# A change to a kernel

A Trainium2 kernel in raw Bass. Each change is traced through the code before it is run; then its result is given, and at the end why.

## The inputs

From the reference program:

~~~python
D_MODEL = 1024
BATCH = 1
SEQ = 256
DEPTH = 2
CHUNK = 64
Q_BLOCK = 128
HEAD_DIM = 64
ATTN_HEADS = D_MODEL // 128
CONV_GROUPS = D_MODEL // 256
HGRN_HEADS = D_MODEL // 256
CONV_WIDTH = 3
ATTN_W = ATTN_HEADS * HEAD_DIM
CONV_C = CONV_GROUPS * HEAD_DIM
HGRN_W = HGRN_HEADS * HEAD_DIM
D_MIX = ATTN_W + CONV_C + HGRN_W
IN_SIZES = (ATTN_W, ATTN_W, ATTN_W, ATTN_HEADS,
            CONV_C, CONV_C, CONV_C,
            HGRN_W, HGRN_W, HGRN_W, HGRN_W)
D_IN = sum(IN_SIZES)
IN_SPLITS = [int(v) for v in np.cumsum(IN_SIZES)[:-1]]
D_FF = (7 * D_MODEL) // 2
N_EXPERTS = 8
TOP_K = 2
N_DENSE = (DEPTH + 1) // 2
N_MOE = DEPTH // 2
EPS = 1e-6
FORGET_BIAS_MEAN = 3.0
MASK_VALUE = -1e30
MASK_LOG_DECAY = -1e4
TINY = 1e-30
GRID_W = 64
A_HEADS = 8
A_KV_HEADS = 2
A_GROUP = A_HEADS // A_KV_HEADS
A_HEAD_DIM = 64
AXIAL_THETA = 10000.0
B_HEADS = 8
B_QK_DIM = 32
B_V_DIM = 2 * B_QK_DIM
B_ROT_DIM = B_QK_DIM // 4
ROPE_THETA = 500000.0
C_HEADS = 8
C_Q_RANK = 384
def setup_inputs(seed=0):
    out = dict(first_inputs(seed))
    for name, value in second_inputs(seed + 1).items():
        if name != "x":
            out[name + "_2"] = value
    return out
def setup_inputs(seed=0):
    import zlib
    import numpy as np
    out = dict(_drawn_inputs(seed))
    spreads = {}
    factors = {'hgrn_lb_logits': 6.948,
     'moe_router_b': 4.407,
     'ln1_g_2': 6.103,
     'a_q_norm_2': 8.0,
     'a_k_norm_2': 8.0,
     'b_lambda_2': 5.302,
     'b_subln_2': 8.0,
     'c_q_norm_2': 8.0,
     'c_kv_norm_2': 8.0,
     'ln2_g_2': 3.248,
     'final_g_2': 2.739}
    for name, (base, spread) in spreads.items():
        noise = np.random.default_rng([zlib.crc32(name.encode()), seed]).standard_normal(out[name].shape)
        drawn = base * np.exp(spread * noise) if base else spread * noise
        out[name] = __import__('jax').numpy.asarray(drawn.astype(out[name].dtype))
    for name, factor in factors.items():
        out[name] = (out[name] * factor).astype(out[name].dtype)
    return out
~~~

## The kernel

This version passes the check below. Parts that the changes do not touch are left out, as marked.

~~~python
import itertools
from contextlib import ExitStack
import numpy as np
import concourse.bass as bass
from concourse import mybir
F32 = mybir.dt.float32
F32R = mybir.dt.float32r
ACT = mybir.ActivationFunctionType
ALU = mybir.AluOpType
AX = mybir.AxisListType.X
P = 128
S = 256
NT = S // P
D = 1024
DK = D // P
# ... lines 16 to 21 stand in the diff
RAW = 4
SPLIT = 3
LEAD = 2
EPS = 1e-6
TINY = 1e-30
LN_CUT = 2.0 ** -60
NEG = -1e30
LEVELS = 8
PB = 4
# ... lines 31 to 37 left out
QW = NOPE + ROT
MIX1 = 17
MIX2 = 37
U_FIRST = 2 * MIX1 + 3 * G1
# ... lines 42 to 46 left out
U_MOE = PER_G * NG
U_SECOND = U_FIRST + U_MOE
U_ALL = U_SECOND + 2 * (MIX2 + 2 * G2)
MOE_ORDER = [0, 1, 2, 3]
# ... lines 51 to 53 left out
V1 = dict(norm_mix=(0, 8), norm_ffn=(8, 16), mix_gain=(16, 24), qg=(24, 25), kg=(25, 26),
          conv=(26, 32), fbias=(32, 40), wf=(40, 104))
V1N = 104
V2 = dict(ln1=(0, 8), ln2=(8, 16), aq=(16, 17), ak=(17, 18), bsub=(18, 19), cq=(19, 22),
# ... lines 58 to 64 stand in the diff
        self.n = 0
    def next(self, k=1):
        self.n += k
        return self.n
class Counts:
    def __init__(self):
        self.of = {}
    def next(self, sem, k=1):
        return self.of.setdefault(sem.name, Count()).next(k)
# ... lines 74 to 82 stand in the diff
        self.then, self.layer, self.wide, self.half_tanh = then, layer, wide, half_tanh
def build(nc, io):
    ctx = ExitStack()
    with ctx:
        def sem(name):
            return ctx.enter_context(nc.semaphore(name))
# ... lines 89 to 101 left out
        flogit_done, flogit_taken, softplus_done, lsf_ready, dcum_done, decay_taken, decay_rest = (
            sem(n) for n in ("flogit_done", "flogit_taken", "softplus_done", "lsf_ready", "dcum_done",
                             "decay_taken", "decay_rest"))
        lb_shifted, lb_ready, rq_gated = sem("lb_shifted"), sem("lb_ready"), sem("rq_gated")
# ... lines 106 to 113 stand in the diff
        rk_turned, rk_ready, cum_done, cum_exped, decayed_ready = (
            sem(n) for n in ("rk_turned", "rk_ready", "cum_done", "cum_exped", "decayed_ready"))
        level_done, level_masked, level_added, cross_done, cross_taken, hgrn_done, hgrn_taken = (
# ... lines 117 to 149 left out
        top = (nc.sbuf_base + 63) // 64 * 64
        def at(name, shape, offset, dtype=F32):
            return nc.alloc_sbuf_tensor_at(name, shape, dtype, offset=offset)
        def rows(shape):
            n = 4
            for x in shape[1:]:
                n *= x
            return (n + 31) // 32 * 32
        class Region:
            def __init__(self, start):
                self.top = start
            def put(self, name, shape, dtype=F32):
                t = at(name, shape, self.top, dtype)
                self.top += rows(shape)
                return t
# ... lines 165 to 175 left out
        v2 = base.put("v2", [P, DEPTH, V2N])
        vx = base.put("vx", [P, 8 + 64 + 8 + 64])
        selT = base.put("selT", [16, DK, P], F32R)
        ident = base.put("ident", [P, P])
# ... lines 180 to 186 left out
        selw = base.put("selw", [P, DK, 16])
# ... lines 188 to 191 left out
        arena = base.top
        c1 = Region(arena)
        v1 = c1.put("v1", [P, DEPTH, V1N])
        PS = ctx.enter_context(nc.psum_tensor("PS", [P, 8, 512], F32))
        def banks(b, n):
            return PS[:, b:b + n, :].rearrange("p b c -> p (b c)")
        def pair(t, i):
            return t[:, 2 * i:2 * i + 2, :].rearrange("p t s -> p (t s)")
        def flat(t):
            return t[:].rearrange("p t s -> p (t s)")
# ... lines 202 to 211 stand in the diff
        yT = c1.put("yT", [P, DK, S])
        rgs = c1.put("rgs", [P, 2, S])
        rw = Region(c1.top)
# ... lines 215 to 221 left out
        rd = Region(rw.top)
# ... lines 223 to 227 left out
        r = Region(rd.top)
        uhi = [r.put("uhi1", [P, DK, S], F32R)]
        ulo = [r.put("ulo1", [P, DK, S], F32R)]
# ... lines 231 to 246 stand in the diff
        ke = rh.put("ke", [P, 2, LEVELS, P])
        kx = rh.put("kx", [P, 2, P])
        assert rh.top <= rd.top + (PB + 2) * rows([P, 4, S])
# ... lines 250 to 252 left out
        ry = Region(rw.top)
        yhi = ry.put("yhi", [P, DK, S], F32R)
        ylo = ry.put("ylo", [P, DK, S], F32R)
        rf = Region(c1.top)
# ... lines 257 to 344 left out
        def fox_heads(l):
            jobs = []
            for t in range(NT):
                for c in range(2):
                    def head(i, c=c):
                        return 4 * c + SLOT[i]
                    def operands(i, t=t, head=head):
                        h = head(i)
                        lo = HD * (h % 2)
                        return (qkT[lo:lo + HD, h // 2, t * P:(t + 1) * P],
# ... lines 355 to 362 stand in the diff
            return jobs
        def axial_heads():
            jobs = []
            for t in range(NT):
                for c in range(2):
                    def operands(i, t=t, c=c):
                        h, lo = 4 * (i // 2) + 2 * c + i % 2, HD * (i // 2)
                        return qa[lo:lo + HD, h % 4, t * P:(t + 1) * P], qa[lo:lo + HD, 4, :]
                    jobs.append(Heads(operands,
                                      value=lambda i, b: va[:, b, i // 2 * HD:(i // 2 + 1) * HD],
                                      place=lambda i: (HD * (i % 2), i // 2),
                                      dst=y2[:, c:4:2, t * P:(t + 1) * P]))
            return jobs
        def four_heads(t, c, operands, value, y_tiles, less=None):
            return Heads(lambda i: operands(4 * c + SLOT[i], t),
                         value=value and (lambda i, b: value(4 * c + SLOT[i], b)),
                         place=lambda i: (HD * (SLOT[i] % 2), SLOT[i] // 2),
                         dst=y2[:, y_tiles + 2 * c:y_tiles + 2 * c + 2, t * P:(t + 1) * P], less=less)
        def diff_heads():
            jobs = []
            for t in range(NT):
                for c in range(2):
                    for part in range(2):
                        def operands(h, t, part=part):
                            lo = HD * (h % 2) + 32 * part
                            return qkb[lo:lo + 32, h // 2, t * P:(t + 1) * P], qkb[lo:lo + 32, 4 + h // 2, :]
                        jobs.append(four_heads(
                            t, c, operands, (lambda h, b: vb[:, b, h * HD:(h + 1) * HD]) if part else None, 4,
                            less=nlam[:, 2:3] if part else None))
# ... lines 392 to 404 left out
        def sync_program(sp):
            def load(s):
                if s >= RAW:
                    sp.wait_ge(lo_ready, s - RAW + 1)
                if U_FIRST <= s < U_SECOND:
                    src = io["wm"][MOE_ORDER[s - U_FIRST]]
                else:
                    src = io["ws"][s if s < U_FIRST else s - U_MOE]
                sp.dma_start(raw[s % RAW][:], src).then_inc(raw_landed[s % RAW], 16)
            load(0)
            sp.dma_start(v1[:], io["v1"]).then_inc(v1_loaded, 16)
            for j in range(DK // 2):
                sp.dma_start(xT[:, 2 * j:2 * j + 2, :], io["xT"][:, 2 * j:2 * j + 2, :]).then_inc(x_loaded[j], 16)
            load(1)
# ... lines 419 to 425 stand in the diff
                load(s)
            sp.wait_ge(expert_added, 4 * NE)
            flag = sp.value_load(overflow[0:1, 0:1], min_val=0, max_val=1)
            with sp.If(flag > 0):
                for r in range(1, ROUNDS):
                    with sp.Fori(0, NE) as e:
                        for i in range(PER_G * GE):
                            n = (r - 1) * U_MOE + i
                            sp.wait_ge(over_used, e * (PER_G * GE) + (n + 1))
                            sp.dma_start(slow_raw[:], io["wm"][bass.ds(e * (PER_G * GE) + i, 1), :, :].rearrange(
                                "a p n -> p (a n)")).then_inc(over_landed, 16)
                sp.wait_ge(over_added, 4 * NE * (ROUNDS - 1))
            for name in TABLES2:
                sp.dma_start(tables[name][:], io[name]).then_inc(tables_loaded, 16)
            for s in range(U_SECOND + RAW, U_ALL):
                load(s)
            for j in range(DK // 2):
                sp.wait_ge(h_scaled, 4 * 4 + j + 1)
                sp.dma_start(io["out"][:, 2 * j:2 * j + 2, :], hT[:, 2 * j:2 * j + 2, :]).then_inc(stored, 16)
            sp.wait_ge(stored, 16 * (DK // 2))
        def scalar_program(act):
# ... lines 447 to 449 left out
            def after(sem, k=1):
                act.wait_ge(sem, C.next(sem, k))
# ... lines 452 to 454 left out
            def split_hi(s):
# ... lines 456 to 458 left out
                act.activation(whi[s % SPLIT][:], raw[s % RAW][:], ACT.Copy).then_inc(hi_ready, 1)
# ... lines 460 to 473 left out
            def split_x(i, j):
                gain = norm_gain(i)
                x_pair(i, j)
                dst, done = (hhi, h_hi) if i % 2 else (uhi[i // 4], u_hi)
# ... lines 478 to 484 left out
            def root(bank, columns=False):
                after(summed)
                if columns:
                    act.activation(rcol[:, 0:NT], PS[:, bank + 1, 0:NT], ACT.Sqrt, bias=epsc[:],
                                   scale=1.0 / D).then_inc(col_rooted, 1)
                act.activation(rstd[:], PS[:, bank, 0:S], ACT.Sqrt, bias=epsc[:], scale=1.0 / D).then_inc(rooted, 1)
            def split_normed():
                for j in range(DK // 2):
                    after(h_scaled)
                    act.activation(hhi[:, 2 * j:2 * j + 2, :], hT[:, 2 * j:2 * j + 2, :], ACT.Copy).then_inc(h_hi, 1)
            def out_of(bank, dst, scale=1.0, func=ACT.Copy, wide=None):
                act.wait_ge(unit_used, take())
                src = PS[:, bank, :] if wide is None else PS[:, bank, :].rearrange("p (t c) -> p t c", t=wide)
                act.activation(dst, src, func, scale=scale).then_inc(drained, 1)
# ... lines 499 to 505 left out
            def take_out(filled):
                if filled:
                    f, used = filled
                    act.wait_ge(unit_used, used)
                    src = PS[:, 7, :] if f.wide is None else PS[:, 7, :].rearrange("p (t c) -> p t c", t=f.wide)
                    if f.half_tanh is not None:
                        act.activation(f.half_tanh, src, ACT.Tanh, scale=0.5)
                    act.activation(f.dst, src, f.func, scale=f.scale).then_inc(drained, 1)
                    C.next(drained)
            def head_square(src, sq):
                act.activation(sq, src, ACT.Square).then_inc(hn_squared, 1)
            def head_root(bank, rows_, scale):
                after(hn_summed)
                act.activation(rs[0:rows_, :], PS[0:rows_, bank, 0:S], ACT.Sqrt, bias=epsc[0:rows_, :],
                               scale=scale).then_inc(hn_rooted, 1)
# ... lines 521 to 525 left out
            def attention(jobs, pbs, pts, fill_every=1, halves=(), early=None, behind=None):
                turned_before, mixed_before = C.now(turned), C.now(mixed)
                turns = list(itertools.accumulate(j.value is not None for j in jobs))
                k = 0
                for n in range(len(jobs) + 2):
# ... lines 531 to 535 left out
                    if n < len(jobs):
                        j, pb, b, w = jobs[n], pbs[n % PB], 2 * (n % 2), jobs[n].keys
                        sp = PS[:, b:b + 2, :].rearrange("p b (h k) -> p b h k", h=2)
                        m, z = stat[:, n % PB, 0:4], stat[:, n % PB, 4:8]
                        if n >= PB:
# ... lines 541 to 548 stand in the diff
                        after(mixed)
                        act.activation(jobs[n - 2].dst, PS[:, 6, 0:2 * P].rearrange("p (t q) -> p t q", t=2),
                                       ACT.Copy).then_inc(mixed_out, 1)
                        C.next(mixed_out)
                    if 1 <= n <= len(jobs) and jobs[n - 1].value:
                        kb = jobs[n - 1].keys // P
                        tp = banks(4, 2).rearrange("p (h b q) -> p h b q", h=4, b=NT)
                        after(turned)
                        if k >= 2:
                            act.wait_ge(mixed, mixed_before + k - 1)
                        act.activation(pts[k % 2][:, :, 0:kb, :], tp[:, :, 0:kb, :], ACT.Copy).then_inc(pt_ready, 1)
# ... lines 560 to 563 left out
            def first_mixer(l):
# ... lines 565 to 584 left out
                act.activation(flat(rk), PS[:, 4, :], ACT.Copy).then_inc(rk_ready, 1)
                cum_exp()
                out_of(7, pair(qkT, 0))
                z, a, e = (ft[:, i, :].rearrange("p (t h) -> p t h", t=NT) for i in range(3))
                after(flogit_taken)
                step(act.activation(a, z, ACT.Abs))
                step(act.activation(e, a, ACT.Exp, scale=-1.0))
                act.activation(a, e, ACT.Ln, bias=1.0).then_inc(softplus_done, 1)
# ... lines 593 to 601 stand in the diff
                out_of(7, vtok[:, :, 0:UC], wide=NT)
                cum_exp()
                head_root(5, 16, 1.0 / HD)
                C.next(hn_applied, 4)
# ... lines 606 to 608 left out
                act.activation(aX.rearrange("p (b s) -> p b s", b=2), PS[:, 0:2, 0:2 * P], ACT.Copy).then_inc(cross_taken, 1)
                out_of(6, flat(cb))
                after(hgrn_done)
                act.activation(pair(yT, 3), PS[:, 5, :], ACT.Copy).then_inc(hgrn_taken, 1)
# ... lines 613 to 620 left out
                def split_y(j):
                    act.activation(yhi[:, 2 * j:2 * j + 2, :], yT[:, 2 * j:2 * j + 2, :], ACT.Copy).then_inc(y_hi, 1)
                attention(fox_heads(l), pb1, pt1, behind=early_norm)
                act.wait_ge(mixed_out, C.now(mixed_out))
# ... lines 625 to 647 left out
            def out_to_router():
# ... lines 649 to 651 left out
                for j in range(DK // 2):
# ... lines 653 to 656 left out
                    act.activation(xg[:, 2 * j, :], xT[:, 2 * j, :], ACT.Copy, scale=gain(2 * j)).then_inc(gained_act, 1)
            def router():
                after(logits_done)
                act.activation(rs[0:NE, :], PS[0:NE, 0, 0:S], ACT.Copy).then_inc(logits_out, 1)
                after(summed)
                act.activation(rcol[:, 0:NT], PS[:, 1, 0:NT], ACT.Sqrt, bias=epsc[:], scale=1.0 / D).then_inc(col_rooted, 1)
# ... lines 663 to 667 left out
                act.activation(ex, ex, ACT.Exp).then_inc(logits_exped, 1)
                token_rows(1)
            def token_rows(t):
                act.activation(rows_hi_T[:, t, :], banks(4 + 2 * t, 2), ACT.Copy, scale=rcol[:, t:t + 1]).then_inc(rows_hi, 1)
            def cum_exp():
                after(cum_done)
                act.activation(qe[:].rearrange("p g l s -> p (g l s)"), banks(0, 4), ACT.Exp).then_inc(cum_exped, 1)
            def swiglu():
                def up(g):
# ... lines 677 to 684 left out
                    act.activation(ahi[i][:], sil[i][:].rearrange("p (t s) -> p t s", t=2), ACT.Copy).then_inc(ff_hi, 1)
# ... lines 686 to 691 left out
            def routed(r):
                for i in range(16):
                    es, k, b = slice(4 * (i // DK), 4 * (i // DK) + 4), i % DK, i % 4 * 2
                    after(gathered_hi)
                    act.activation(xghi[:, es, k, :], PS[:, b, :].rearrange("p (e s) -> p e s", e=4),
                                   ACT.Copy).then_inc(taken_act, 1)
                after(places_turned)
                act.activation(pm[:].rearrange("p e s -> p (e s)"), banks(0, 4), ACT.Copy).then_inc(places_taken, 1)
            def experts():
# ... lines 701 to 709 left out
                def down(n):
                    take()
                    used = take()
                    if n == NG - 1:
                        after(half_out)
                        act.activation(ohi[:, 0:512], PS[:, 0, :], ACT.Copy).then_inc(out_hi, 1)
                        act.wait_ge(unit_used, used)
                        act.activation(ohi[:, 512:], PS[:, 1, :], ACT.Copy).then_inc(out_hi, 1)
                    elif n % GE == GE - 1:
                        act.wait_ge(unit_used, used)
                        act.activation(ohi[:], banks(0, 2), ACT.Copy).then_inc(out_hi, 1)
                def turn():
                    after(moe_turned)
                    act.activation(mahi[:].rearrange("p f s -> p (f s)"), PS[:, 6, :], ACT.Copy).then_inc(moe_hi, 1)
# ... lines 724 to 729 left out
            def over_round(r):
# ... lines 731 to 733 left out
                with act.Fori(0, NE) as e:
                    act.activation(xshi[:].rearrange("p k s -> p (k s)"),
                                   xghi[:, bass.ds(e, 1), :, :].rearrange("p a k s -> p (a k s)").bitcast(F32),
                                   ACT.Copy).then_inc(over_tokens, 1)
                    act.activation(pms[:], pm[:, bass.ds(e, 1), :].rearrange("p a s -> p (a s)").bitcast(F32),
                                   ACT.Copy).then_inc(over_tokens, 1)
                    for g in range(GE):
# ... lines 741 to 744 left out
                        act.activation(mahi[:].rearrange("p f s -> p (f s)"), PS[:, 6, :], ACT.Copy).then_inc(over_hi, 1)
                    act.wait_ge(over_used, e * (PER_G * GE) + ((r - 1) * U_MOE + PER_G * GE + 1))
                    act.activation(ohi[:], banks(0, 2), ACT.Copy).then_inc(over_out_hi, 1)
                    act.wait_ge(over_added, e * 4 + ((r - 1) * NE * 4 + 4))
            def second_mixer(l):
# ... lines 750 to 756 left out
                act.activation(nlam[:, 0:2], nlam[:, 0:2], ACT.Exp).then_inc(lam_exped, 1)
# ... lines 758 to 765 left out
                act.activation(va[:].rearrange("p t c -> p (t c)"), PS[:, 4, 0:S], ACT.Copy).then_inc(va_ready, 1)
# ... lines 767 to 772 left out
                act.wait_ge(mixed_out, C.now(mixed_out))
# ... lines 774 to 788 left out
                for i in range(2):
                    act.wait_ge(unit_used, take())
                    act.activation(qc[0:NOPE, 4 * i:4 * i + 4, :],
                                   banks(2 * i, 2).rearrange("p (h s) -> p h s", s=S)[0:NOPE, :, :], ACT.Copy,
                                   scale=QW ** -0.5).then_inc(drained, 1)
# ... lines 794 to 808 left out
                for jj in range(2):
                    take()
                    for i in range(2):
                        after(merged)
                        act.activation(mhi[:, 4 * jj + 2 * i:4 * jj + 2 * i + 2, :],
                                       mg[:, 4 * jj + 2 * i:4 * jj + 2 * i + 2, :], ACT.Copy,
                                       scale=0.5).then_inc(merged_hi, 1)
                take()
                out_to_x(5 + 2 * l)
            def relu_ffn(l):
                def up(g):
# ... lines 820 to 824 left out
                    act.activation(bhi[i][:], rl[i][:].rearrange("p (t s) -> p t s", t=2), ACT.Copy).then_inc(ff_hi, 1)
# ... lines 826 to 862 left out
        def vector_program(dve):
# ... lines 864 to 866 left out
            def after(sem, k=1):
                dve.wait_ge(sem, C.next(sem, k))
# ... lines 869 to 880 left out
            def split_x(i, j):
                gain = norm_gain(i)
                hi, lo, taken, done = (hhi, hlo, h_hi, h_ready) if i % 2 else (uhi[i // 4], ulo[i // 4], u_hi, u_ready)
# ... lines 884 to 891 left out
            def presum_out():
                dve.tensor_tensor(hT[:, 0, :], hT[:, 0, :], hT[:, 1, :], ALU.add).then_inc(presummed, 1)
# ... lines 894 to 952 left out
            def rope(buf, nt, n, which, tmp):
# ... lines 954 to 962 left out
                dve.tensor_tensor(buf, buf, tmp, ALU.add).then_inc(rope_done, 1)
                C.next(rope_done)
            def rope_c(dst, src, turned_src, tmp, scale):
# ... lines 966 to 972 left out
                dve.tensor_tensor(dst, dst, tmp, ALU.add).then_inc(rope_done, 1)
                C.next(rope_done)
            def gate(n, jj, i, bank):
                dst = pair(mg, 2 * jj + i)
                dve.scalar_tensor_tensor(out=gs[i][:] if n else dst, in0=pair(sg, 4 * n + 2 * jj + i), scalar=1.0,
                                         in1=PS[:, bank, :], op0=ALU.add, op1=ALU.mult).then_inc(gated, 1)
# ... lines 979 to 986 left out
            def attention(jobs, pbs, fill_every=1, halves=(), early=None, behind=None):
                turned_before = C.now(turned)
                turns = list(itertools.accumulate(j.value is not None for j in jobs))
                C.next(turned, turns[-1])
                for n in range(len(jobs) + 2):
                    if n < len(jobs):
                        j, pb, b, w = jobs[n], pbs[n % PB], 2 * (n % 2), jobs[n].keys
# ... lines 994 to 1012 stand in the diff
                        used = take()
                    if early and n > len(jobs):
                        early()
                    if n < len(jobs):
                        after(exped)
                        step(dve.reciprocal(z, z))
                        for i in range(4):
                            ins = dve.tensor_scalar(pb[:, i, 0:w], pb[:, i, 0:w], z[:, i:i + 1], None, ALU.mult)
                        if j.less is not None:
                            step(ins)
                            first = pbs[(n - 1) % PB]
                            ins = dve.scalar_tensor_tensor(out=first[:], in0=pb[:], scalar=j.less, in1=first[:],
                                                           op0=ALU.mult, op1=ALU.add)
                        ins.then_inc(probs_ready, 1)
                        C.next(probs_ready)
                        if j.value is None:
                            dve.wait_ge(probs_ready, C.now(probs_ready))
# ... lines 1030 to 1037 left out
            def short_conv(l):
# ... lines 1039 to 1047 left out
                dve.tensor_tensor(pair(yT, 2), flat(cb), flat(cy), ALU.mult).then_inc(conv_ready, 1)
            def levels(t, vs):
                for v in vs:
                    b = v % 2 * 2
                    after(level_done)
                    mask = lmask[:, v, :].unsqueeze(1).unsqueeze(1).to_broadcast([P, 2, 2, P])
                    dst = aT[:, t, :] if v == 0 else am
# ... lines 1055 to 1058 left out
                    if v:
                        dve.tensor_tensor(aT[:, t, :], aT[:, t, :], am[:], ALU.add).then_inc(level_added, 1)
# ... lines 1061 to 1069 left out
            def first_mixer(l):
                take()
                inverse(True)
                normed(2 * l, True)
                used = take()
                dve.wait_ge(unit_used, used)
                scaled(7, flat(rq)).then_inc(rows_taken, 1)
# ... lines 1077 to 1082 stand in the diff
                after(z_sigmoid)
                if l:
                    over = lambda x: x[:].unsqueeze(1).to_broadcast([P, NT, S])
                    after(lb_ready)
                    step(dve.tensor_scalar(om[:], lb[:], -1.0, 1.0, ALU.mult, ALU.add))
                    step(dve.tensor_tensor(lf[:], lf[:], over(om), ALU.mult))
                    step(dve.tensor_tensor(lf[:], lf[:], over(lb), ALU.add))
# ... lines 1090 to 1096 left out
                dve.tensor_tensor(lf[:], lf[:], lf2[:], ALU.add).then_inc(decays_ready, 1)
# ... lines 1098 to 1101 left out
                fb = vec1(l, "fbias").unsqueeze(1).to_broadcast([P, NT, NH])
                after(flogit_done)
                dve.tensor_tensor(z, PS[:, 5, 0:NT * NH].rearrange("p (t h) -> p t h", t=NT), fb,
                                  ALU.add).then_inc(flogit_taken, 1)
                drain()
                levels(0, (0, 1, 2))
                after(softplus_done)
                dve.scalar_tensor_tensor(out=lsf[:], in0=z, scalar=0.0, in1=a, op0=ALU.min,
                                         op1=ALU.subtract).then_inc(lsf_ready, 1)
# ... lines 1111 to 1118 stand in the diff
                drain()
                dve.wait_ge(decayed_ready, C.now(decayed_ready))
                step(dve.tensor_copy(kx[:], ke[:, :, LEVELS - 1, :]))
# ... lines 1122 to 1162 left out
            def add_to_x(j):
                out = pair(xT, j)
                dve.tensor_tensor(out, out, PS[:, j, :], ALU.add).then_inc(x_added, 1)
# ... lines 1166 to 1245 left out
            def router():
# ... lines 1247 to 1257 left out
                dve.tensor_tensor(ex, lg, m.unsqueeze(2).to_broadcast([P, NT, NE]), ALU.subtract).then_inc(logits_less, 1)
# ... lines 1259 to 1273 left out
            def gating():
# ... lines 1275 to 1279 left out
                dve.tensor_tensor(ex, ex, m.unsqueeze(2).to_broadcast([P, NT, NE]), ALU.mult).then_inc(gates_ready, 1)
            def routed(r):
                sl = small[:, 416:432] if r else slots
                if r:
                    dve.tensor_scalar(sl, slots, float(-P * r), None, ALU.add).then_inc(slots_shifted, 1)
                    after(slots_shifted)
                def place(es):
# ... lines 1287 to 1507 left out
        def tensor_program(pe):
# ... lines 1509 to 1513 left out
            def after(sem, k=1):
                pe.wait_ge(sem, C.next(sem, k))
            def empty(b, n, sem):
                emptied[b:b + n] = [(sem, C.next(sem))] * n
            def claim(b, n=1):
                for sem, value in dict.fromkeys(x for x in emptied[b:b + n] if x):
                    pe.wait_ge(sem, value)
                emptied[b:b + n] = [None] * n
            def mm(out, a, b, start, stop):
                return pe.matmul(out, a, b, start=start, stop=stop, skip_group_check=True)
# ... lines 1524 to 1648 left out
            def attention(jobs, pbs, pts, fill_every=1, halves=(), behind=None):
                before = C.now(probs_ready)
                C.next(probs_ready, len(jobs))
                turns = weighs = 0
                for n in range(len(jobs) + 2):
                    if n < len(jobs):
                        j, b, w = jobs[n], 2 * (n % 2), jobs[n].keys
                        sp = PS[:, b:b + 2, :].rearrange("p b (h k) -> p b h k", h=2)
                        claim(b, 2)
                        for i in (0, 2, 1, 3):
# ... lines 1659 to 1673 stand in the diff
                        claim(6)
                        after(pt_ready)
                        low, high = (sorted((i for i in range(4) if j.place(i)[0] == lo), key=lambda i: j.place(i)[1])
                                     for lo in (0, HD))
                        for two in zip(low, high):
                            for b in range(j.keys // P):
                                for i in two:
                                    lo, col = j.place(i)
                                    ins = mm(PS[lo:lo + HD, 6, col * P:(col + 1) * P], j.value(i, b), pt[:, i, b, :],
                                             b == 0, b == j.keys // P - 1)
                        ins.then_inc(mixed, 1)
# ... lines 1685 to 1694 left out
                    if 1 <= n <= len(jobs) and jobs[n - 1].value:
# ... lines 1696 to 1699 left out
                        pe.wait_ge(probs_ready, before + n)
# ... lines 1701 to 1703 left out
                        ins.then_inc(turned, 1)
# ... lines 1705 to 1708 left out
            def forget_logits(l):
                wf = vec1(l, "wf").rearrange("p (k h) -> p k h", k=DK)
                claim(5)
                pe.wait_ge(h_scaled, C.now(h_scaled))
                for t in range(NT):
                    for k in range(DK):
                        ins = mm(PS[:, 5, t * NH:(t + 1) * NH], hT[:, k, t * P:(t + 1) * P], wf[:, k, :],
                                 k == 0, k == DK - 1)
# ... lines 1717 to 1732 stand in the diff
                after(decays_ready)
                kp = PS[:, 4, :].rearrange("p (g s) -> p g s", g=2)
                for g in range(2):
                    for t in range(NT):
                        ins = pe.transpose(kp[:, g, t * P:(t + 1) * P], rkt[:, t, g * P:(g + 1) * P], ident[:])
                ins.then_inc(rk_turned, 1)
                empty(4, 1, rk_ready)
            def decay_sums(t):
                claim(0, 4)
# ... lines 1742 to 1747 left out
            def levels(t, vs):
                for v in vs:
# ... lines 1750 to 1753 left out
                    for h in range(4):
                        lo, g = HD * (h % 2), h // 2
# ... lines 1756 to 1761 left out
            def across():
                claim(0, 2)
                for h in range(4):
                    lo, g = HD * (h % 2), h // 2
# ... lines 1766 to 1769 left out
            def recurrence_out():
# ... lines 1771 to 1773 left out
                for h in range(4):
                    lo = HD * (h % 2)
# ... lines 1776 to 2171 left out
            block.tensor(tensor_program)
def constants():
    f = np.float32
# ... lines 2175 to 2182 stand in the diff
        n = 1 << v
        mid = tt // (2 * n) * (2 * n) + n - 1
        m = np.where(tt > mid, (s > mid) & (s <= tt), (s > tt) & (s <= mid))
        bsum[:, :, v, :] = m[:, None, :]
        lmask[:, v, :] = (s // (2 * n) == tt // (2 * n)) & (s // n % 2 == 0) & (tt // n % 2 == 1)
    bsum[:, 0, LEVELS - 1, :] = s > tt
    bsum[:, 1, LEVELS - 1, :] = s <= tt
    lmask[:, LEVELS - 1, :] = s == tt
    c["bsum"], c["lmask"] = bsum.reshape(P, NT, -1), lmask
# ... lines 2192 to 2204 left out
    row, col = angles(pos // 64, 32, 10000.0), angles(pos % 64, 32, 10000.0)
    spans = dict(A=(P, [(a + o, g) for a in (0, 64) for o, g in ((0, row), (32, col))]),
                 B=(P, [(a, angles(pos, 8, 500000.0)) for a in range(0, P, 32)]),
                 C=(96, [(64, angles(pos, 32, 10000.0))]))
    for which, (n, sp) in spans.items():
        c["cos" + which], c["sin" + which], c["rot" + which] = rotary(n, sp)
    turn = c.pop("rotC").sum(0)[NOPE:QW, None]
    c["sinC"] = np.concatenate([c["sinC"], turn * c["sinC"][NOPE:QW]])
    sel_c = np.zeros((P, 5, 16), f)
    sel_c[:, 0:3, 0] = 1 / 384
# ... lines 2215 to 2221 stand in the diff
    selw = np.zeros((P, DK, 16), f)
    for k in range(DK):
        selw[np.arange(P), k, 2 * k + half] = 1
    c["selw"] = selw
    c["selT"] = np.ascontiguousarray(selw.transpose(2, 1, 0))
# ... lines 2227 to 2239 left out
def pack(inp):
# ... lines 2241 to 2264 left out
        both = [h * QW + d for h in range(NH) for d in [*range(QW), *range(QW - ROT // 2, QW), *range(NOPE, QW - ROT // 2)]]
# ... lines 2266 to 2279 left out
    two = lambda v: np.concatenate([v, v])[:, None]
# ... lines 2281 to 2288 left out
    v2 = []
# ... lines 2290 to 2302 left out
def kernel(**inputs):
# ... lines 2304 to 2307 left out
    io = {k: nc.dram_tensor(f"in_{k}", a.shape, F32, kind="ExternalInput").ap() for k, a in arrays.items()}
    io["out"] = nc.dram_tensor("out_T", (P, DK, S), F32, kind="ExternalOutput").ap()
# ... lines 2310 to 2313 left out
~~~

## The check

Each version is built for the chip and then run in the instruction-level simulator with its race detector on. The run must end, and the outputs must be finite and agree with the reference within bounds. A version can fail by a data race, a semaphore race, a deadlock, NaN or inf, wrong values, a read of memory that it has not written, or a refusal by the build. The simulator fills memory that was never written with NaN and refuses most reads of bytes that still belong to an earlier tile.

## Change 1, to the kernel above

~~~diff
--- before.py
+++ after.py
@@ -16,6 +16,8 @@
 DEPTH = 2
 HD = 64
 NH = 8
+LOW = 32
+ND = LOW + NH
 SLOT = [0, 2, 1, 3]
 UNIT = 2048
 UC = UNIT // DK
@@ -58,7 +60,7 @@
           ckv=(22, 24), lam=(24, 152), lam_init=(152, 153))
 V2N = 153
 LAMBDA_INIT = [0.8 - 0.6 * float(np.exp(-0.3 * l)) for l in range(DEPTH)]
-TABLES1 = ("tri", "cmask", "bsum", "lmask", "onehot", "lbw")
+TABLES1 = ("tri", "future", "bsum", "lmask", "onehot", "lbw")
 TABLES2 = ("cosA", "sinA", "rotA", "cosB", "sinB", "rotB", "cosC", "sinC", "selC", "selCT")
 class Count:
     def __init__(self):
@@ -74,9 +76,9 @@
     def now(self, sem):
         return self.of.setdefault(sem.name, Count()).n
 class Heads:
-    def __init__(self, pair, value, place, dst, keys=S, bias=None, decay=None, less=None):
+    def __init__(self, pair, value, place, dst, keys=S, decay=None, less=None):
         self.pair, self.value, self.place, self.dst = pair, value, place, dst
-        self.keys, self.bias, self.decay, self.less = keys, bias, decay, less
+        self.keys, self.decay, self.less = keys, decay, less
 class Projection:
     def __init__(self, dst, tokens=False, scale=1.0, func=ACT.Copy, then=None, layer=None, wide=None, half_tanh=None):
         self.dst, self.tokens, self.scale, self.func = dst, tokens, scale, func
@@ -106,8 +108,8 @@
         hn_squared, hn_summed, hn_rooted, hn_inverse, hn_spread, hn_applied = (
             sem(n) for n in ("hn_squared", "hn_summed", "hn_rooted", "hn_inverse", "hn_spread",
                              "hn_applied"))
-        scored, biased, max_ready, exped, probs_ready, turned, pt_ready, mixed, mixed_out = (
-            sem(n) for n in ("scored", "biased", "max_ready", "exped", "probs_ready", "turned", "pt_ready",
+        scored, max_ready, exped, probs_ready, turned, pt_ready, mixed, mixed_out = (
+            sem(n) for n in ("scored", "max_ready", "exped", "probs_ready", "turned", "pt_ready",
                              "mixed", "mixed_out"))
         conv_ready, z_sigmoid, f_clipped, f_logged, decays_ready = (
             sem(n) for n in ("conv_ready", "z_sigmoid", "f_clipped", "f_logged", "decays_ready"))
@@ -202,10 +204,11 @@
         iota = c1.put("iota", [P, P])
         at_moe = c1.top
         tri = c1.put("tri", [P, NT, S])
-        cmask = c1.put("cmask", [P, NT, S])
+        future = c1.put("future", [P, 2, P], F32R)
+        ident_r = c1.put("ident_r", [P, P], F32R)
         bsum = c1.put("bsum", [P, NT, LEVELS * P])
         lmask = c1.put("lmask", [P, LEVELS, P])
-        onehot = c1.put("onehot", [NH, NH, P], F32R)
+        onehot = c1.put("onehot", [ND, NH, P], F32R)
         lbw = c1.put("lbw", [P, DEPTH, S])
         lb = c1.put("lb", [P, S])
         om = c1.put("om", [P, S])
@@ -231,16 +234,15 @@
         ra = Region(rd.top)
         pb1 = [ra.put(f"pb1{i}", [P, 4, S]) for i in range(PB)]
         pt1 = [ra.put(f"pt1{i}", [P, 4, NT, P]) for i in range(2)]
-        r = Region(ra.top)
+        r = Region(ra.top - rows([P, P]))
         selT_in = r.put("selT_in", [16, DK, P])
-        onehot_in = r.put("onehot_in", [NH, NH, P])
+        onehot_in = r.put("onehot_in", [ND, NH, P])
+        future_in = r.put("future_in", [P, P])
         qkT = ra.put("qkT", [P, 8, S])
-        assert r.top <= ra.top
+        assert r.top <= ra.top, (r.top, ra.top)
         vtok = ra.put("vtok", [P, NT, 512])
-        nd_hi = ra.put("nd_hi", [NH, S], F32R)
-        nd_lo = ra.put("nd_lo", [NH, S], F32R)
+        nd = ra.put("nd", [ND, S], F32R)
         lsf = ra.put("lsf", [P, NT, NH])
-        dq = ra.put("dq", [P, NT, NH])
         ft = ra.put("ft", [P, 3, NT * NH])
         rh = Region(rd.top)
         qe = rh.put("qe", [P, 2, LEVELS, P])
@@ -355,8 +357,7 @@
                                 qkT[lo:lo + HD, 4 + h // 2, 0:(t + 1) * P])
                     jobs.append(Heads(
                         operands, keys=(t + 1) * P,
-                        decay=lambda i, nd, t=t, head=head: (onehot[:, head(i), :], nd[:, 0:(t + 1) * P]),
-                        bias=lambda i, t=t, head=head: (dq[:, t, head(i):head(i) + 1], cmask[:, t, 0:(t + 1) * P]),
+                        decay=lambda i, t=t, head=head: (onehot[:, head(i), :], nd[:, 0:(t + 1) * P]),
                         value=lambda i, b, head=head: vtok[:, b, head(i) * HD:(head(i) + 1) * HD],
                         place=lambda i: (HD * (SLOT[i] % 2), SLOT[i] // 2),
                         dst=yT[:, 2 * c:2 * c + 2, t * P:(t + 1) * P]))
@@ -419,7 +420,7 @@
             load(2)
             load(3)
             for name, t in (("selT", selT_in), ("onehot", onehot_in), ("lbw", lbw), ("ident", ident), ("bsum", bsum),
-                            ("lmask", lmask), ("selw", selw), ("tri", tri), ("cmask", cmask), ("v2", v2), ("vx", vx),
+                            ("lmask", lmask), ("selw", selw), ("tri", tri), ("future", future_in), ("v2", v2), ("vx", vx),
                             ("iota", iota)):
                 sp.dma_start(t[:], io[name]).then_inc(small_loaded, 16)
             for s in range(4, U_SECOND + RAW):
@@ -541,8 +542,7 @@
                             act.wait_ge(turned, turned_before + turns[n - PB + (jobs[n - PB].value is None)])
                         after(max_ready)
                         for i in range(4):
-                            src = pb[:, i, 0:w] if j.bias else sp[:, i // 2, i % 2, 0:w]
-                            ins = act.activation(pb[:, i, 0:w], src, ACT.Exp, bias=m[:, i:i + 1],
+                            ins = act.activation(pb[:, i, 0:w], sp[:, i // 2, i % 2, 0:w], ACT.Exp, bias=m[:, i:i + 1],
                                                  accum_out=z[:, i:i + 1])
                         ins.then_inc(exped, 1)
                     if n >= 2 and jobs[n - 2].value:
@@ -593,9 +593,7 @@
                 out_of(6, pair(qkT, 1))
                 out_of(7, pair(qkT, 2))
                 after(dcum_done)
-                act.activation(dq[:], PS[:, 5, 0:NT * NH].rearrange("p (t h) -> p t h", t=NT),
-                               ACT.Copy).then_inc(decay_taken, 1)
-                act.activation(nd_hi[:], PS[0:NH, 4, 0:S], ACT.Copy, scale=-1.0).then_inc(decay_taken, 1)
+                act.activation(nd[0:NH, :], PS[0:NH, 4, 0:S], ACT.Copy, scale=-1.0).then_inc(decay_taken, 1)
                 out_of(6, pair(qkT, 3))
                 act.wait_ge(drained, C.now(drained))
                 head_square(qkT[:], hT[:])
@@ -994,19 +992,8 @@
                         sp = PS[:, b:b + 2, :].rearrange("p b (h k) -> p b h k", h=2)
                         m, z = stat[:, n % PB, 0:4], stat[:, n % PB, 4:8]
                         after(scored)
-                        if j.bias:
-                            if n >= PB:
-                                dve.wait_ge(turned, turned_before + turns[n - PB])
-                            for i in range(4):
-                                col, mask = j.bias(i)
-                                ins = dve.scalar_tensor_tensor(out=pb[:, i, 0:w], in0=sp[:, i // 2, i % 2, 0:w],
-                                                               scalar=col, in1=mask, op0=ALU.add, op1=ALU.add)
-                            ins.then_inc(biased, 1)
-                            after(biased)
-                            dve.tensor_reduce(m, pb[:, :, 0:w], AX, ALU.max, negate=True).then_inc(max_ready, 1)
-                        else:
-                            dve.tensor_reduce(m.rearrange("p (b h) -> p b h", b=2), sp[:, :, :, 0:w], AX, ALU.max,
-                                              negate=True).then_inc(max_ready, 1)
+                        dve.tensor_reduce(m.rearrange("p (b h) -> p b h", b=2), sp[:, :, :, 0:w], AX, ALU.max,
+                                          negate=True).then_inc(max_ready, 1)
                     if n % fill_every == 0:
                         fill()
                     if n < len(halves) and halves[n][2] == 0:
@@ -1077,6 +1064,9 @@
                 if l == 0:
                     after(small_loaded, 16 * 12)
                     dve.tensor_copy(selT[:], selT_in[:])
+                    dve.tensor_copy(future[:], future_in[:].unsqueeze(1).to_broadcast([P, 2, P]))
+                    dve.tensor_copy(ident_r[:], ident[:])
+                    dve.memset(nd[:].bitcast(F32), 0.0)
                     dve.tensor_copy(onehot[:], onehot_in[:]).then_inc(selectors_cast, 1)
                     after(selectors_cast)
                     dve.tensor_tensor(lb[:], lbw[:, 1, :], lbw[:, 0, :], ALU.subtract).then_inc(lb_shifted, 1)
@@ -1111,8 +1101,9 @@
                 drain()
                 levels(0, (3, 4, 5))
                 drain()
-                after(decay_taken, 2)
-                dve.scalar_tensor_tensor(out=nd_lo[:], in0=PS[0:NH, 4, 0:S], scalar=-1.0, in1=nd_hi[:].bitcast(F32),
+                after(decay_taken)
+                dve.scalar_tensor_tensor(out=nd[LOW:ND, :], in0=PS[0:NH, 4, 0:S], scalar=-1.0,
+                                         in1=nd[0:NH, :].bitcast(F32),
                                          op0=ALU.mult, op1=ALU.subtract).then_inc(decay_rest, 1)
                 step(dve.tensor_scalar(qs1[:], vec1(l, "qg"), HD ** -0.5, None, ALU.mult))
                 levels(0, (6, 7))
@@ -1659,15 +1650,11 @@
                             ins = mm(sp[:, i // 2, i % 2, 0:w], *j.pair(i), i % 2 == 0, j.decay is None)
                         if j.decay:
                             for i in range(4):
-                                out = sp[:, i // 2, i % 2, 0:w]
-                                mm(out, *j.decay(i, nd_hi), False, False)
-                                ins = mm(out, *j.decay(i, nd_lo), False, True)
+                                mm(sp[:, i // 2, i % 2, 0:w], *j.decay(i), False, False)
+                            for i in range(2):
+                                ins = mm(sp[:, i, :, w - P:w], ident_r[:], future[:], False, True)
                         ins.then_inc(scored, 1)
-                        if j.bias:
-                            empty(b, 2, biased)
-                            C.next(exped)
-                        else:
-                            empty(b, 2, exped)
+                        empty(b, 2, exped)
                     if n >= 2 and jobs[n - 2].value:
                         j, pt = jobs[n - 2], pts[weighs % 2]
                         weighs += 1
@@ -1717,16 +1704,11 @@
                 ins.then_inc(flogit_done, 1)
                 empty(5, 1, flogit_taken)
             def forget_sums():
-                claim(4, 2)
+                claim(4)
                 after(lsf_ready)
-                for t in range(NT):
-                    for b in range(t + 1):
-                        mm(PS[:, 5, t * NH:(t + 1) * NH], tri[:, b, t * P:(t + 1) * P], lsf[:, b, :], b == 0, b == t)
                 for b in range(NT):
                     ins = mm(PS[0:NH, 4, 0:S], lsf[:, b, :], tri[:, b, :], b == 0, b == NT - 1)
                 ins.then_inc(dcum_done, 1)
-                empty(5, 1, decay_taken)
-                C.next(decay_taken)
                 empty(4, 1, decay_rest)
             def keys_turned():
                 claim(4)
@@ -2175,8 +2157,8 @@
     s, t = np.arange(P)[:, None], np.arange(S)[None, :]
     c = {}
     c["tri"] = np.stack([(s + b * P <= t) for b in range(NT)], 1).astype(f)
-    c["cmask"] = np.stack([np.where(t <= s + b * P, 0.0, NEG) for b in range(NT)], 1).astype(f)
     tt = np.arange(P)[None, :]
+    c["future"] = np.where(tt <= s, 0.0, NEG).astype(f)
     bsum = np.zeros((P, NT, LEVELS, P), f)
     lmask = np.zeros((P, LEVELS, P), f)
     for v in range(LEVELS - 1):
@@ -2215,7 +2197,10 @@
     sel_c[:, 3:5, 1] = 1 / 256
     c["selC"] = sel_c
     c["selCT"] = np.ascontiguousarray((sel_c != 0).astype(f).transpose(2, 1, 0))
-    c["onehot"] = np.repeat(np.eye(NH, dtype=f)[:, :, None], P, 2)
+    onehot = np.zeros((ND, NH, P), f)
+    for lo in (0, LOW):
+        onehot[lo:lo + NH] = np.eye(NH, dtype=f)[:, :, None]
+    c["onehot"] = onehot
     c["ident"] = np.eye(P, dtype=f)
     c["iota"] = np.broadcast_to(np.arange(1, P + 1, dtype=f), (P, P)).copy()
     half = np.arange(P) // HD
~~~

### Trace

1. The hunks in order.
- Constants: `LOW = 32`, `ND = 40`. `TABLES1` swaps `cmask` for `future`.
- `Heads` loses `bias`; semaphore `biased` goes.
- SBUF: `cmask` becomes `future` and `ident_r` in F32R; `onehot` grows to 40 partitions. The staging region starts 512 bytes lower and adds `future_in`. `nd_hi`, `nd_lo` and `dq` become one `nd` of 40 partitions.
- `fox_heads` drops `bias`; `decay` loses its argument. The sync load list swaps one name.
- ACT: Exp always reads PSUM, and the `dq` copy goes. DVE: the bias branch goes, three setup instructions are added, and the low part goes to `nd[LOW:ND]`.
- PE: one decay matmul per head, a mask matmul per bank, `empty(b, 2, exped)` always. `forget_sums` leaves bank 5 alone.
- Constants: `future` and the doubled `onehot`.

2. Staging space. `rows` gives `selT_in` 8·128·4 = 4096 bytes, `onehot_in` 4096 and `future_in` 512, in all 8704. From `ra.top - 512` the end is old top + 8192. `qkT` is 8·256·4 = 8192, so `assert r.top <= ra.top` holds with equality. The persistent side shrinks: 2048 becomes 1024 + 512, and 1024 + 1024 + 64 becomes 1024.

3. Does the 512-byte shift collide with something live early? `pb1` and `pt1` take 4·4096 + 2·4096 = 24576 bytes from `rd.top`, so `selT_in` begins at +24064, in the tail of `pt1[1]`. `uhi` and `ulo` end at +16384; `qe`, `ke` and `kx` end at +17408. `pt1` is written by ACT only after `turned`, which needs `probs_ready` from DVE, later on DVE's program than the staging copies. `qkT` is first written by `out_of(7, pair(qkT, 0))`, after `cum_exp()` waits for `cum_done`; those sums need decays that DVE forms after `after(selectors_cast)`. Ordered.

4. Load count. The names are selT, onehot, lbw, ident, bsum, lmask, selw, tri, future, v2, vx, iota: twelve, matching `after(small_loaded, 16 * 12)`. The copies of `future_in`, `ident` and the memset stand after that wait and before the increment on `onehot`'s copy. `future_in[:].unsqueeze(1).to_broadcast([P, 2, P])` matches [P, 2, P].

5. Who writes every byte of `nd`? The memset covers partitions 0–39, ACT writes 0–7, DVE writes 32–39. Partitions 8–31 come from the memset only, and only for `l == 0`. Could layer 1 see something else there? The FFN region `rf` starts at `c1.top`, and its extent is left out, so it may overwrite those rows. `onehot` has zeros in rows 8–31, so finite leftovers contribute exactly 0. They would have to be inf or NaN, or bytes that now belong to another tile, to matter, and the passing layer 0 leaves finite activations. In layer 0 the memset supplies zeros, so no unwritten NaN enters the K = 40 contraction.

6. Order around `nd`. The ACT write of rows 0–7 follows `dcum_done`, which follows `lsf_ready` from DVE, after the memset. DVE then runs `after(decay_taken)`; ACT now increments once per layer and DVE counts once, so values are 1 and 2. PE no longer counts `decay_taken` at all. PE reaches `nd` after `claim(4)` has waited on `decay_rest`, set by `empty(4, 1, decay_rest)` and consumed at the next user of bank 4.

7. Operand legality. The DVE instruction takes `PS[0:NH, 4, 0:S]` and `nd[0:NH]`, one PSUM input and one SBUF input, both starting at partition 0, and writes at partition 32. The Trainium skill's PSUM page limits tensor inputs from PSUM to one, and the skill's Vector page treats inputs and output in different start quadrants as an ordinary held case. The hang clause there needs two SBUF tensor inputs, absent here. `onehot[:, h, :]` and `nd[:, 0:w]` both start at partition 0 with 40 rows. Whether the builder objects to a memset through `.bitcast(F32)` of an F32R buffer is not decided by any printed line.

8. Bank 5. `forget_sums` used to claim banks 4 and 5. Now `emptied[5]` still holds `flogit_taken` from `forget_logits`, and stays until the next `claim(5)`. The last reader of bank 5 is DVE's `flogit_taken` add, since the `dq` copy is gone. So a later claim waits for the right reader.

9. The scores group. Order is i = 0, 2, 1, 3 with `start` for i % 2 == 0. So bank b is started by head 0, bank b + 1 by head 2, and heads 1 and 3 land on clear bits and overwrite. Four decay matmuls accumulate; then for i = 0, 1 the mask adds into `sp[:, i, :, w - P:w]`, a [128, 2, 128] output matching `future`. All of those columns already hold scores, at w = 128 (columns 0–127) and w = 256 (128–255). The PSUM page of the Trainium skill says a matmul without `first_mm` adds where the bit is set, which is so here. No second start reopens a bank.

10. Mask orientation. out[q, h, k] = Σ ident[s, q]·future[s, h, k] = future[q, k], which is 0 for k ≤ q and -1e30 otherwise. For t = 0 this is the old `cmask` block; for t = 1 the first 128 keys are unmasked, as before. Products 0·(-1e30) are finite zeros.

11. Does losing the query term change results? `dq` was one value per query row, constant over keys, and softmax subtracts the row maximum: it cancels. The maximum now comes from masked PSUM scores, so future keys never set it; Exp of about -1e30 gives 0 and `accum_out` sums only valid keys. Magnitudes in PSUM before the add were already scores minus decay.

12. Attention semaphores. DVE reads banks after `scored`; ACT's Exp follows `max_ready`; PE's `claim(b, 2)` waits for `exped`, which implies that both readers are done. Two jobs later the same banks are claimed with that count. The deleted DVE wait on `turned` guarded DVE's write of `pb`; ACT now writes first and keeps `act.wait_ge(turned, ...)` for n ≥ 4. DVE writes `pb` only after `exped`. The old `C.next(exped)` bookkeeping is replaced by the `C.next` inside `empty`, one per job either way.

13. Weighing. Nothing followed reaches a failure. The riskiest new access is the contraction over `nd` rows 8–31, closed by `dve.memset(nd[:].bitcast(F32), 0.0)` for layer 0 and, if the leftovers are finite and no other tile's, by the zero rows of `onehot` for layer 1. The remaining doubt lies with builder rules for F32R and unseen uses of removed names. The forecast is a pass.

Verdict before the run: it passes the check (chance of passing: 82 in 100).

### Result

The version failed with a data race.

~~~text
PsumBankConflict: PSUM bank conflict (core 0): PE WRITE(PS) and the earlier PE WRITE(PS) both use PSUM bank 1, partitions 0-31, and nothing orders them: the earlier instruction is PE instruction #669 and engine PE is only synchronized with PE instructions through #605. PSUM collision: two Tensor Engine matmuls from different row tiles (stationary operands at SBUF partitions 64 and 0, tiling mode 64x128) write the same PSUM bank quadrant (partitions 0-127 and 0-127) without ordering. The PE array runs different row tiles of one tiling mode concurrently; on trn2 this is NRT error 1004 (PSUM_COLLISION) at 4 or more fp32 columns per matmul and silently wrong sums at 1-2 columns.
Prior Instruction I-8921 :  PE Matmult out=[dt.float32@PS_set+768:[[4096, 128], [1, 128]]] in=[dt.float32@qkT_116_set+132352:[[2048, 64], [1, 128]], dt.float32@qkT_116_set+131328:[[2048, 64], [1, 128]]] start_tensor_calc=False stop_tensor_calc=False tile_size=(64, 128) tile_position=(64, 0) 
Current Instruction I-8924 :  PE Matmult out=[dt.float32@PS_set+512:[[4096, 128], [1, 128]]] in=[dt.float32r@nd_118_set:[[256, 40], [1, 128]], dt.float32r@onehot_87_set+128:[[1024, 40], [1, 128]]] start_tensor_calc=False stop_tensor_calc=False tile_size=(64, 128) tile_position=(0, 0) 
~~~

## Trying a fix

The message sets two PE writes in bank 1 against each other. The earlier one, `PS_set+768`, is a score matmul whose `qkT` operands start at partition 64. The current one, `PS_set+512`, is the decay matmul of i = 2. With `SLOT`, i = 2 and 3 are odd heads, so `lo` is 64 and bank b + 1 is filled from row tile 64. `ND = LOW + NH` with `LOW = 32` gives the decay matmul 40 rows, hence `tile_size=(64, 128)` at position (0, 0): the same tiling mode, another row tile, the same bank. The old operands had 8 rows, which do not need a 64-row tile. This repair takes the decay matmul out of 64-row mode while keeping one matmul per head. `LOW = 64` gives 72 rows, which need the full array, as the mask matmul already does. Splitting it again would undo the change, and a wait inside every job would add a semaphore.

~~~diff
--- before.py
+++ after.py
@@ -17,5 +17,5 @@
 HD = 64
 NH = 8
-LOW = 32
+LOW = 64
 ND = LOW + NH
 SLOT = [0, 2, 1, 3]
~~~

Decay and mask matmuls then both use the full array, with no second row tile in their mode; a change of mode between scores and decays was already accepted in the passing kernel. Bytes per partition stay the same, and 64 is a legal start partition. The memset and `onehot` follow `ND`. The new risk is rows 8 to 63 of `nd` in layer 1, which may hold leftovers and must be finite. A hidden F32R or ordering fault is also possible. Chance of passing: 82 in 100.

The patched version passed the check.

The run bears out that 72 contraction rows take the decay matmul out of the mode it shared with the scores, though no tile size is printed for that run; the patched version was not run on a chip. The patch cures the fault and adds no wait. Hi and low parts still share one matmul per head. It widens the zero-weighted band of `nd` to rows 8 to 63, whose leftovers in layer 1 must stay finite; the pass shows this for the checked inputs alone. Which later writes reach those bytes before layer 1 stands in lines left out. The printed lines show no second place to mend.

## Why change 1 failed

The deciding rule stands in the message and in the Trainium skill's PSUM page: TensorE writes from different row tiles of one tiling mode into one bank and quadrant can collide unless something orders them, and queue order is not enough. Before the change the `NH` = 8 rows of `nd_hi` and `nd_lo` likely fit a smaller tile, so scores and decays had different modes. Each matmul of the pair writes 128 fp32 columns, for which the message gives NRT error 1004 on trn2; the failing version was not run on a chip.

The trace in hindsight. Step 9 fell short, though what it says of the accumulate bits holds. It traced the very bank and order, with slot i = 2 starting bank b + 1, then closed with "No second start reopens a bank". It tested the accumulate bits alone and made no check of PE's writes into one bank against each other. The PSUM page it cited also forbids unordered writes from different row tiles of one tiling mode into one bank quadrant.

Step 7 noted "both start at partition 0 with 40 rows" without asking which row tile 40 rows take: they exceed 32 and fit 64. With `lo = HD * (h % 2)` placing bank b + 1's scores at row 64, the printed lines were enough to suspect the clash before the run. Step 7 also misstated the held rule: it compares start quadrants with those of earlier Vector instructions, not an instruction's inputs with its own output. That slip does not bear on this failure.

Step 13 forecast a pass, which was wrong, and ranked the unused `nd` rows as the riskiest access. Step 5 assumed rather than showed that they are finite in layer 1; the patched version has the same kind of gap, over rows 8 to 63, and passed.

To carry over. When a change alters the contraction rows or the start partition of a matmul that writes a bank other matmuls write, work out its row tile from the start partition, and work out its tiling mode, which here (64x128 in the message) followed from the contraction rows and the output partitions. Two different row tiles of one mode must not write the same bank quadrant unordered.
